# Placement of the gain, bias and sink preparation within the q/k/v projection loop, on the tensor and vector engines

A Trainium2 kernel in raw Bass, reviewed for correctness before it was run.

## The reference

~~~python
import jax, jax.numpy as jnp
from jax import lax
import numpy as np
D_MODEL = 1024
BATCH = 1
SEQ = 512
DEPTH = 1
PLE_DIM = 256
POOL_GROUPS = 4
POOL_GROUP_DIM = 128
POOL_WINDOWS = (2, 4, 8, 16)
POOL_DIM = POOL_GROUPS * POOL_GROUP_DIM
N_HEADS = 8
N_KV_HEADS = 2
HEAD_DIM = 64
Q_GROUP = N_HEADS // N_KV_HEADS
Q_DIM = N_HEADS * HEAD_DIM
KV_DIM = N_KV_HEADS * HEAD_DIM
WINDOW = 128
ATTN_BLOCK = 128
IN_DIM = POOL_DIM + Q_DIM + 2 * KV_DIM
N_EXPERTS = 64
N_EXPERT_GROUPS = 8
TOPK_GROUPS = 4
TOP_K = 8
EXPERT_DIM = 256
SHARED_DIM = 256
ROUTED_SCALE = 2.5
MOE_BLOCK = 256
EPS = 1e-6
kernel_name = "hybrid_pool_swa_moe_block"
def rmsnorm(x, g):
    xf = x.astype(jnp.float32)
    xf = xf * lax.rsqrt(jnp.mean(xf * xf, axis=-1, keepdims=True) + EPS)
    return xf.astype(x.dtype) * g
def alibi_slopes(n_heads):
    return jnp.asarray(2.0 ** (-8.0 * (np.arange(n_heads) + 1) / n_heads), dtype=jnp.float32)
def pool_mixer(u, w_mix, scale):
    B, S, _ = u.shape
    uf = u.astype(jnp.float32).reshape(B, S, POOL_GROUPS, POOL_GROUP_DIM)
    cs = jnp.concatenate([jnp.zeros((B, 1, POOL_GROUPS, POOL_GROUP_DIM), jnp.float32),
                          jnp.cumsum(uf, axis=1)], axis=1)
    t = jnp.arange(S)
    outs = []
    for g, w in enumerate(POOL_WINDOWS):
        lo = jnp.maximum(t + 1 - w, 0)
        window_sum = cs[:, 1:, g] - cs[:, lo, g]
        count = jnp.minimum(t + 1, w).astype(jnp.float32)[None, :, None]
        outs.append(window_sum / count - uf[:, :, g])
    pooled = jnp.stack(outs, axis=2).astype(u.dtype)
    mixed = jnp.einsum('bsgc,gcd->bsgd', pooled, w_mix)
    return mixed.reshape(B, S, POOL_DIM) * scale
def swa_attention(q, k, v, q_gain, k_gain, sinks):
    B, S, _ = q.shape
    nb = S // ATTN_BLOCK
    q = rmsnorm(q.reshape(B, S, N_HEADS, HEAD_DIM), q_gain)
    k = rmsnorm(k.reshape(B, S, N_KV_HEADS, HEAD_DIM), k_gain)
    v = v.reshape(B, S, N_KV_HEADS, HEAD_DIM)
    qb = q.reshape(B, nb, ATTN_BLOCK, N_KV_HEADS, Q_GROUP, HEAD_DIM).astype(jnp.float32)
    def band(t):
        tb = t.reshape(B, nb, ATTN_BLOCK, N_KV_HEADS, HEAD_DIM)
        prev = jnp.concatenate([jnp.zeros_like(tb[:, :1]), tb[:, :-1]], axis=1)
        return jnp.concatenate([prev, tb], axis=2).astype(jnp.float32)
    kw, vw = band(k), band(v)
    scores = jnp.einsum('bnqkgd,bnskd->bnkgqs', qb, kw) * (HEAD_DIM ** -0.5)
    i = jnp.arange(ATTN_BLOCK)[:, None]
    j = jnp.arange(2 * ATTN_BLOCK)[None, :]
    dist = (ATTN_BLOCK + i - j)
    in_window = (dist >= 0) & (dist < WINDOW)
    key_exists = (jnp.arange(nb)[:, None] > 0) | (jnp.arange(2 * ATTN_BLOCK)[None, :] >= ATTN_BLOCK)
    mask = in_window[None] & key_exists[:, None, :]
    slopes = alibi_slopes(N_HEADS).reshape(N_KV_HEADS, Q_GROUP)
    scores = scores - slopes[:, :, None, None] * dist.astype(jnp.float32)
    scores = jnp.where(mask[None, :, None, None], scores, -jnp.inf)
    sink = sinks.astype(jnp.float32).reshape(N_KV_HEADS, Q_GROUP)[None, None, :, :, None, None]
    m = jnp.maximum(jnp.max(scores, axis=-1, keepdims=True), sink)
    e = jnp.exp(scores - m)
    probs = e / (jnp.sum(e, axis=-1, keepdims=True) + jnp.exp(sink - m))
    out = jnp.einsum('bnkgqs,bnskd->bnqkgd', probs, vw)
    return out.reshape(B, S, Q_DIM).astype(q.dtype)
def swiglu(x, wg, wu, wd):
    return (jax.nn.silu(x @ wg) * (x @ wu)) @ wd
def route(h, w_router, bias):
    T = h.shape[0]
    scores = jax.nn.sigmoid(h.astype(jnp.float32) @ w_router.astype(jnp.float32))
    choice = scores + bias.astype(jnp.float32)
    grp = choice.reshape(T, N_EXPERT_GROUPS, N_EXPERTS // N_EXPERT_GROUPS)
    grp_score = lax.top_k(grp, 2)[0].sum(-1)
    _, top_groups = lax.top_k(grp_score, TOPK_GROUPS)
    gmask = jax.nn.one_hot(top_groups, N_EXPERT_GROUPS, dtype=jnp.float32).sum(1) > 0
    emask = jnp.repeat(gmask, N_EXPERTS // N_EXPERT_GROUPS, axis=1)
    _, idx = lax.top_k(jnp.where(emask, choice, -jnp.inf), TOP_K)
    w = jnp.take_along_axis(scores, idx, axis=1)
    w = w / (jnp.sum(w, axis=-1, keepdims=True) + 1e-20) * ROUTED_SCALE
    return idx, w
def routed_experts(h, idx, w, w_gate, w_up, w_down):
    T, D = h.shape
    A = T * TOP_K
    e_flat = idx.reshape(A).astype(jnp.int32)
    tok_flat = (jnp.arange(A, dtype=jnp.int32) // TOP_K)
    w_flat = w.reshape(A)
    order = jnp.argsort(e_flat)
    e_sorted = e_flat[order]
    counts = jnp.bincount(e_flat, length=N_EXPERTS).astype(jnp.int32)
    start = jnp.cumsum(counts) - counts
    padded = (counts + MOE_BLOCK - 1) // MOE_BLOCK * MOE_BLOCK
    pend = jnp.cumsum(padded)
    pstart = pend - padded
    dest = pstart[e_sorted] + (jnp.arange(A, dtype=jnp.int32) - start[e_sorted])
    n_blocks = -(-A // MOE_BLOCK) + N_EXPERTS
    P = n_blocks * MOE_BLOCK
    tok_buf = jnp.full((P,), T, jnp.int32).at[dest].set(tok_flat[order])
    w_buf = jnp.zeros((P,), jnp.float32).at[dest].set(w_flat[order])
    block_e = jnp.minimum(jnp.searchsorted(pend, jnp.arange(n_blocks, dtype=jnp.int32) * MOE_BLOCK,
                                           side='right'), N_EXPERTS - 1)
    h_pad = jnp.concatenate([h, jnp.zeros((1, D), h.dtype)], axis=0)
    def body(acc, xs):
        tok, wt, e = xs
        y = swiglu(h_pad[tok], w_gate[e], w_up[e], w_down[e])
        return acc.at[tok].add(y.astype(jnp.float32) * wt[:, None]), None
    acc, _ = lax.scan(body, jnp.zeros((T + 1, D), jnp.float32),
                      (tok_buf.reshape(n_blocks, MOE_BLOCK), w_buf.reshape(n_blocks, MOE_BLOCK), block_e))
    return acc[:T].astype(h.dtype)
def setup_inputs(seed: int = 0) -> dict:
    key = jax.random.key(seed)
    ks = jax.random.split(key, 32)
    f32 = jnp.float32
    L, D = DEPTH, D_MODEL
    def nrm(k, shape, fan_in):
        return jax.random.normal(k, shape, f32) * (fan_in ** -0.5)
    def gain(k, shape):
        return 1.0 + 0.05 * jax.random.normal(k, shape, f32)
    return {
        "x": jax.random.normal(ks[0], (BATCH, SEQ, D), f32),
        "p": jax.random.normal(ks[1], (DEPTH, BATCH, SEQ, PLE_DIM), f32),
        "g_mix": gain(ks[2], (L, D)),
        "w_in": nrm(ks[3], (L, D, IN_DIM), D),
        "w_pool_mix": nrm(ks[4], (L, POOL_GROUPS, POOL_GROUP_DIM, POOL_GROUP_DIM), POOL_GROUP_DIM),
        "pool_scale": gain(ks[5], (L, POOL_DIM)),
        "w_branch_a": nrm(ks[6], (L, POOL_DIM, D), POOL_DIM),
        "q_gain": gain(ks[7], (L, HEAD_DIM)),
        "k_gain": gain(ks[8], (L, HEAD_DIM)),
        "attn_sinks": 0.5 * jax.random.normal(ks[9], (L, N_HEADS), f32),
        "w_branch_b": nrm(ks[10], (L, Q_DIM, D), Q_DIM),
        "w_gate": nrm(ks[11], (L, D, 2 * D), D),
        "b_gate": 0.1 * jax.random.normal(ks[12], (L, 2 * D), f32),
        "w_out": nrm(ks[13], (L, D, D), D),
        "g_ffn": gain(ks[14], (L, D)),
        "w_router": nrm(ks[15], (L, D, N_EXPERTS), D),
        "router_bias": 0.01 * jax.random.normal(ks[16], (L, N_EXPERTS), f32),
        "w_exp_gate": nrm(ks[17], (L, N_EXPERTS, D, EXPERT_DIM), D),
        "w_exp_up": nrm(ks[18], (L, N_EXPERTS, D, EXPERT_DIM), D),
        "w_exp_down": nrm(ks[19], (L, N_EXPERTS, EXPERT_DIM, D), EXPERT_DIM),
        "w_sh_gate": nrm(ks[20], (L, D, SHARED_DIM), D),
        "w_sh_up": nrm(ks[21], (L, D, SHARED_DIM), D),
        "w_sh_down": nrm(ks[22], (L, SHARED_DIM, D), SHARED_DIM),
        "g_ple": gain(ks[23], (L, D)),
        "w_ple_gate": nrm(ks[24], (L, D, D), D),
        "w_ple_proj": nrm(ks[25], (L, PLE_DIM, D), PLE_DIM),
        "g_ple_post": gain(ks[26], (L, D)),
    }
def reference(x, p, g_mix, w_in, w_pool_mix, pool_scale, w_branch_a, q_gain, k_gain, attn_sinks,
              w_branch_b, w_gate, b_gate, w_out, g_ffn, w_router, router_bias, w_exp_gate, w_exp_up,
              w_exp_down, w_sh_gate, w_sh_up, w_sh_down, g_ple, w_ple_gate, w_ple_proj, g_ple_post):
    B, S, D = x.shape
    T = B * S
    for i in range(DEPTH):
        h = rmsnorm(x, g_mix[i])
        u = h @ w_in[i]
        u_pool = u[..., :POOL_DIM]
        q = u[..., POOL_DIM:POOL_DIM + Q_DIM]
        k = u[..., POOL_DIM + Q_DIM:POOL_DIM + Q_DIM + KV_DIM]
        v = u[..., POOL_DIM + Q_DIM + KV_DIM:]
        y_a = pool_mixer(u_pool, w_pool_mix[i], pool_scale[i]) @ w_branch_a[i]
        y_b = swa_attention(q, k, v, q_gain[i], k_gain[i], attn_sinks[i]) @ w_branch_b[i]
        gates = jax.nn.sigmoid(h @ w_gate[i] + b_gate[i])
        merged = gates[..., :D] * y_a + gates[..., D:] * y_b
        x = x + merged @ w_out[i]
        h2 = rmsnorm(x, g_ffn[i]).reshape(T, D)
        idx, wts = route(h2, w_router[i], router_bias[i])
        moe = routed_experts(h2, idx, wts, w_exp_gate[i], w_exp_up[i], w_exp_down[i]) \
            + swiglu(h2, w_sh_gate[i], w_sh_up[i], w_sh_down[i])
        x = x + moe.reshape(B, S, D)
        ple_gate = jax.nn.sigmoid(rmsnorm(x, g_ple[i]) @ w_ple_gate[i])
        x = x + ple_gate * rmsnorm(p[i] @ w_ple_proj[i], g_ple_post[i])
    return x
_drawn_inputs = setup_inputs
def setup_inputs(seed=0):
    import zlib
    import numpy as np
    out = dict(_drawn_inputs(seed))
    spreads = {}
    factors = {'g_ple': 8.0, 'g_ple_post': 3.059}
    for name, (base, spread) in spreads.items():
        noise = np.random.default_rng([zlib.crc32(name.encode()), seed]).standard_normal(out[name].shape)
        drawn = base * np.exp(spread * noise) if base else spread * noise
        out[name] = __import__('jax').numpy.asarray(drawn.astype(out[name].dtype))
    for name, factor in factors.items():
        out[name] = (out[name] * factor).astype(out[name].dtype)
    return out
~~~

## The kernel before

This version passed the check below.

Parts that the change does not touch are left out, as marked.

~~~python
from contextlib import ExitStack
import numpy as np
import concourse.bass as bass
from concourse import mybir
ALU = mybir.AluOpType
ACT = mybir.ActivationFunctionType
AX_X = mybir.AxisListType.X
F32 = mybir.dt.float32
BF16 = mybir.dt.bfloat16
U32 = mybir.dt.uint32
P = 128
T = 512
NT = T // P
D = 1024
KD = D // P
POOL_WINDOWS = (2, 4, 8, 16)
NG = len(POOL_WINDOWS)
PAD = 16
NH, NKV, DH = 8, 2, 64
QD, KVD = NH * DH, NKV * DH
WINDOW = 128
PLE = 256
NE, NEG, EPG = 64, 8, 8
TOPG, TOPK = 4, 8
FE = 256
ROUTED_SCALE = 2.5
EPS = 1e-6
BIG = 3.0e38
CAP = 96
DUMP = T
ACC_ROWS = T + P
ROUNDS = -(-T // CAP)
SLOTS = 12
UNIT = 2048
UNROLL = SLOTS // 3
AHEAD = UNROLL - 1
TURNS = NE // UNROLL
NVEC = 22
LCOL = 6
CHUNK = 8
C_ID, C_SLT, C_ONE = 0, P, 2 * P
C_IOTA = 3 * P
C_IOTA8 = C_IOTA + CAP
C_TILE = C_IOTA8 + 8
C_P = C_TILE + NT
C_NDUMP = C_P + 1
C_IC = C_NDUMP + 1
C_ALL = C_IC + NG * PAD
# ... lines 49 to 74 left out
DENSE = ["q0", "q1", "kv", "pool0", "pool1"] + [f"gate{c}" for c in range(8)] + \
    ["wa0", "wb0", "wa1", "wb1"] + [f"out{c}" for c in range(4)] + ["shg", "shu", "ple", "shd"]
DENSE_SLOT = [u % 8 for u in range(17)] + [1, 2, 3, 4, 5, 6, 7, 8]
DENSE_AT = {name: n for n, name in enumerate(DENSE)}
N_DENSE = len(DENSE)
EXPERT_SLOT = [9, 0, 3, 6]
TAIL_SLOT = [9, 10, 11, 0]
def uses_before(slot, unit):
    return sum(1 for n in range(unit) if DENSE_SLOT[n] == slot)
USES = [uses_before(s, N_DENSE) for s in range(SLOTS)]
def build(nc, t, acc, h2_dram, out):
    ctx = ExitStack()
    with ctx:
        def sb(name, shape, dt=F32):
            return ctx.enter_context(nc.sbuf_tensor(name, shape, dt))
        def sem(name):
            return ctx.enter_context(nc.semaphore(name))
# ... lines 92 to 134 left out
        NR = NT * NE
# ... lines 136 to 143 left out
        LM = NR * LCOL // 2
# ... lines 145 to 152 left out
        O_SLOT = 3
# ... lines 154 to 164 left out
        ps = ctx.enter_context(nc.psum_tensor("ps", [P, 8 * 512], F32))
# ... lines 166 to 172 left out
        ssq_done, rstd_ready, rows_ready = sem("ssq_done"), sem("rstd_ready"), sem("rows_ready")
        hT_ps, hT_ready = sem("hT_ps"), sem("hT_ready")
        vec_ps, vec_ready = sem("vec_ps"), sem("vec_ready")
        qkv_ps, q_copied, kv_copied = sem("qkv_ps"), sem("q_copied"), sem("kv_copied")
# ... lines 177 to 223 left out
        def unit_source(name):
            w_in = t["w_in"][0].rearrange("(p k) n -> p k n", k=KD)
            c0 = {"q0": 512, "q1": 768, "kv": 1024, "pool0": 0, "pool1": 256}
            if name in c0:
                return w_in[:, :, c0[name]:c0[name] + 256]
            n = int(name[-1]) if name[-1].isdigit() else 0
            if name.startswith("gate"):
                return t["w_gate"][0].rearrange("(p k) n -> p k n", k=KD)[:, :, n * 256:(n + 1) * 256]
            if name[:2] in ("wa", "wb"):
                w = t["w_branch_a" if name[1] == "a" else "w_branch_b"][0]
                return w.rearrange("(k p) n -> p k n", p=P)[:, :, n * 512:(n + 1) * 512]
            if name.startswith("out"):
# ... lines 236 to 339 left out
        def _(pool):
# ... lines 341 to 434 left out
            for e in range(NE - UNROLL, NE):
                if e + AHEAD < NE:
                    move(e, e % UNROLL)
                    n_staged += 2
                else:
                    if e + 1 < NE:
                        stage_index(1, e + 1, (e + 1) % UNROLL)
# ... lines 442 to 468 left out
        def _(act):
# ... lines 470 to 481 left out
            def exps(n):
                act.wait_ge(negmax_ready, n + 1)
                o = P if n == 0 else 0
                for h in range(NH):
                    nc.scalar.activation(score[:, h, o:], score[:, h, o:], ACT.Exp, bias=smx[:, 1, h:h + 1],
# ... lines 487 to 518 left out
            def ple_copy(i):
                act.wait_ge(ple_ps, i + 1)
                b = 2 if i % 2 == 0 else 4
                nc.scalar.activation(pp[:, i, :], bank(b, 2), ACT.Square,
                                     accum_out=st[:, 2, i:i + 1]).then_inc(act_step, 1)
# ... lines 524 to 551 left out
                                     scale=slot_w[0:CAP, bass.ds(e, 1)]).then_inc(y_ready, 1)
            act.wait_ge(list_ready, 1)
            act.wait_ge(h2_stored, 16 * NT)
            act.wait_ge(shdown_ps, 2 * NT)
            rows_hi(0, 0)
            silu(0, 0)
            rows_hi(1, 1)
            silu(1, 1)
            rows_hi(2, 2)
            weigh(0, 0)
            for e in range(2, UNROLL):
                silu(e, e % 2)
                rows_hi(e + 1, e + 1)
                weigh(e - 1, e - 1)
            with act.Fori(1, TURNS - 1) as turn:
                for j in range(UNROLL):
                    e = turn * UNROLL + j
                    silu(e, j % 2)
                    rows_hi(e + 1, j + 1)
                    act.wait_ge(added, 16 * (e - 3))
                    weigh(e - 1, (j - 1) % UNROLL)
            for e in range(NE - UNROLL, NE):
                silu(e, e % 2)
                if e + 1 < NE:
                    rows_hi(e + 1, e + 1)
                act.wait_ge(added, 16 * (e - 3))
                weigh(e - 1, (e - 1) % UNROLL)
            act.wait_ge(added, 16 * (NE - 3))
            weigh(NE - 1, (NE - 1) % UNROLL)
            def o_start(j):
                act.wait_ge(added, 16 * NE)
            def o_scalar(e, n, j):
                act.wait_ge(o_over, n + 1)
                act.wait_ge(o_hgT_ps, 2 * n + 2)
                nc.scalar.activation(hgT[0][:, 4:8, :], bank(1)[:, 0:4 * CAP].rearrange("p (k n) -> p k n", k=4),
                                     ACT.Copy).then_inc(o_hgT_hi, 1)
                act.wait_ge(o_gu_ps, n + 1)
                nc.scalar.activation(esilu[0][0:CAP, :], bank(2)[0:CAP, 0:FE], ACT.Silu).then_inc(o_silu, 1)
                act.wait_ge(o_y_ps, n + 1)
                nc.scalar.activation(yrow[0][0:CAP, :], bank(6, 2)[0:CAP, :], ACT.Copy,
                                     scale=o_lst[0:CAP, LCOL + 1:LCOL + 2]).then_inc(o_y, 1)
            further_rounds(act, o_start, o_scalar)
            act.wait_ge(experts_done, 1)
            for i in range(NT):
                act.dma_start(xrow[:, i, :], acc_rows[i]).then_inc(x2_loaded[i], 16)
            for i in range(NT):
                act.wait_ge(x2_loaded[i], 16)
                nc.scalar.activation(rows[:, i, :], xrow[:, i, :], ACT.Square,
                                     accum_out=st[:, 0, 8 + i:9 + i]).then_inc(ssq3_done, 1)
            for i in range(NT):
                for half in range(2):
                    act.wait_ge(final_ps, 2 * i + half + 1)
                    if i >= 2:
                        act.wait_ge(out_ready, i - 1)
                    nc.scalar.activation(sgate[i % 2][:, half * 512:(half + 1) * 512], bank(half), ACT.Sigmoid
                                         ).then_inc(sgate_ready, 1)
        @block.vector
        def _(dve):
            n_step = [0]
            def link(ins):
                n_step[0] += 1
                ins.then_inc(dve_step, 1)
                dve.wait_ge(dve_step, n_step[0])
            def first_rows(i):
                dve.wait_ge(rstd_ready, i + 1)
                nc.vector.tensor_scalar(rows[:, i, :], xrow[:, i, :], st[:, 0, i:i + 1], None, ALU.mult
                                        ).then_inc(rows_ready, 1)
            def first_T(i):
                for half in range(2):
                    dve.wait_ge(hT_ps, 2 * i + half + 1)
                    if i == 0 and half == 0:
                        dve.wait_ge(gmix_loaded, 16)
                    nc.vector.tensor_tensor(
                        actT[:, 4 * half:4 * half + 4, i * P:(i + 1) * P],
                        bank(2 * i + half).rearrange("p (k n) -> p k n", k=4),
                        gcol[:, 0, 4 * half:4 * half + 4].unsqueeze(2).broadcast_to([P, 4, P]), ALU.mult
                    ).then_inc(hT_ready, 1)
            for i in range(NT):
                first_rows(i)
                if i:
                    first_T(i - 1)
            first_T(NT - 1)
            nc.vector.tensor_copy(triT[:, :], cst[:, C_SLT:C_SLT + P])
            nc.vector.tensor_copy(oneT[:, :], cst[:, C_ONE:C_ONE + P])
            def qk_transposed(i):
                dve.wait_ge(qkT_ps, i + 1)
                b = 4 + 2 * (i % 2)
                cols = slice(i * P, (i + 1) * P)
                nc.vector.tensor_scalar(qT[:, :, cols], bank(b).rearrange("p (a n) -> p a n", a=4),
                                        vecT[:, 20:21], None, ALU.mult)
                nc.vector.tensor_scalar(kT[:, :, cols], bank(b + 1)[:, 0:2 * P].rearrange("p (a n) -> p a n", a=2),
                                        vecT[:, 21:22], None, ALU.mult).then_inc(qkT_ready, 1)
            NQK = NH + NKV
            for i in range(NT):
                dve.wait_ge(qkv_ps, 2 * i + 2)
                nc.vector.tensor_copy(rows[:, i, QD:QD + 2 * KVD], bank(2 * (i % 2) + 1)[:, 0:2 * KVD]
                                      ).then_inc(kv_copied, 1)
                dve.wait_ge(kv_copied, i + 1)
                dve.wait_ge(q_copied, i + 1)
                qk = rows[:, i, 0:QD + KVD]
                link(nc.vector.tensor_tensor(qsq, qk, qk, ALU.mult))
                nc.vector.tensor_reduce(st[:, 3, 0:NQK], qsq.rearrange("p (h d) -> p h d", h=NQK), AX_X, ALU.add
                                        ).then_inc(qk_ssq, 1)
                dve.wait_ge(qk_rstd, i + 1)
                qk3 = qk.rearrange("p (h d) -> p h d", h=NQK)
                for kv in range(NKV):
                    nc.vector.tensor_scalar(
                        rows[:, i, 768 + kv * P:768 + (kv + 1) * P].rearrange("p (c d) -> p c d", c=2),
                        qk3[:, NH + kv, :].unsqueeze(1).broadcast_to([P, 2, DH]),
                        st[:, 3, NH + kv:NH + kv + 1], None, ALU.mult)
                nc.vector.tensor_tensor(qk3[:, 0:NH, :], qk3[:, 0:NH, :],
                                        st[:, 3, 0:NH].unsqueeze(2).broadcast_to([P, NH, DH]), ALU.mult
                                        ).then_inc(qk_normed, 1)
                if i < NT - 1:
                    dve.wait_ge(qk_normed, i + 1)
                if i == 0:
                    dve.wait_ge(vec_ps, 1)
                    nc.vector.tensor_copy(vecT[:, :], bank(7)[:, 0:NVEC]).then_inc(vec_ready, 1)
                    nc.vector.tensor_copy(sink[:, :].rearrange("p (kv par half) -> p kv par half", kv=2, par=2),
                                          sink_in[:, :].rearrange("p (kv half par) -> p kv par half", kv=2, half=2)
                                          ).then_inc(dve_step, 1)
                    n_step[0] += 1
                else:
                    qk_transposed(i - 1)
            qk_transposed(NT - 1)
            def softmax_scores(n):
                o = P if n == 0 else 0
                if n == 0:
                    dve.wait_ge(bias_loaded, 16)
                else:
                    dve.wait_ge(probT_ps, 4 * n)
                for b in range(4):
                    dve.wait_ge(score_ps, 4 * n + b + 1)
                    nc.vector.scalar_tensor_tensor(
                        score[:, 2 * b:2 * b + 2, o:],
                        bank(2 + b).rearrange("p (h k) -> p h k", h=2)[:, :, o:], DH ** -0.5,
                        bias_t[:, 2 * b:2 * b + 2, o:], ALU.mult, ALU.add).then_inc(score_read, 1)
                dve.wait_ge(score_read, 4 * n + 4)
                link(nc.vector.tensor_reduce(smx[:, 0, :], score[:, :, o:], AX_X, ALU.max))
                link(nc.vector.tensor_tensor(smx[:, 0, :], smx[:, 0, :], sink[:, :], ALU.max))
                nc.vector.tensor_tensor(smx[:, 3, :], sink[:, :], smx[:, 0, :], ALU.subtract)
                nc.vector.tensor_scalar(smx[:, 1, :], smx[:, 0, :], -1.0, None, ALU.mult).then_inc(negmax_ready, 1)
            def softmax_divide(n):
                o = P if n == 0 else 0
                dve.wait_ge(exp_done, n + 1)
                link(nc.vector.tensor_tensor(smx[:, 5, :], smx[:, 2, :], smx[:, 4, :], ALU.add))
                link(nc.vector.reciprocal(smx[:, 6, :], smx[:, 5, :]))
                nc.vector.tensor_tensor(score[:, :, o:], score[:, :, o:],
                                        smx[:, 6, :].unsqueeze(2).broadcast_to([P, NH, 2 * P - o]), ALU.mult
                                        ).then_inc(prob_ready, 1)
            def prob_transposed(n):
                o = 2 * P if n == 0 else 0
                if n:
                    dve.wait_ge(attn_ps, n)
                for b in range(4):
                    dve.wait_ge(probT_ps, 4 * n + b + 1)
                    nc.vector.tensor_copy(probT[:, b, o:], bank(6 + b % 2)[:, o:]).then_inc(probT_ready, 1)
            def attn_copy(n):
                dve.wait_ge(attn_ps, n + 1)
                nc.vector.tensor_copy(qT[:, :, n * P:(n + 1) * P], bank(6).rearrange("p (a n) -> p a n", a=4)
                                      ).then_inc(attn_ready, 1)
            softmax_scores(0)
            for n in range(NT):
                softmax_divide(n)
                prob_transposed(n)
                if n + 1 < NT:
                    softmax_scores(n + 1)
                attn_copy(n)
            for m in range(KD):
                b = 2 + 2 * (m % 2)
                dve.wait_ge(branch_ps, m + 1)
                dve.wait_ge(gates_ready, 2 * m + 2)
                nc.vector.tensor_tensor(gates[:, m, :], gates[:, m, :], bank(b), ALU.mult).then_inc(dve_step, 1)
                nc.vector.tensor_tensor(gates[:, KD + m, :], gates[:, KD + m, :], bank(b + 1), ALU.mult
                                        ).then_inc(dve_step, 1)
                n_step[0] += 2
                dve.wait_ge(dve_step, n_step[0])
                nc.vector.tensor_tensor(gates[:, m, :], gates[:, m, :], gates[:, KD + m, :], ALU.add
                                        ).then_inc(merged_ready, 1)
            dve.wait_ge(dump_stored, 16)
            def residual(i):
                for half in range(2):
                    dve.wait_ge(x1_ps, 2 * i + half + 1)
                    xs = xrow[:, i, half * 512:(half + 1) * 512]
                    nc.vector.tensor_tensor(xs, xs, bank(half), ALU.add).then_inc(x1_ready, 1)
            def second_rows(i):
                if i == 0:
                    dve.wait_ge(gffn_loaded, 16)
                dve.wait_ge(rstd2_ready, i + 1)
                dve.wait_ge(x1_ready, 2 * i + 2)
                nc.vector.scalar_tensor_tensor(rows[:, i, :], xrow[:, i, :], st[:, 1, i:i + 1], gffn,
                                               ALU.mult, ALU.mult).then_inc(h2_ready, 1)
            def second_T(i):
                for half in range(2):
                    dve.wait_ge(h2T_ps, 2 * i + half + 1)
                    nc.vector.tensor_copy(actT[:, 4 * half:4 * half + 4, i * P:(i + 1) * P],
                                          bank(2 + 2 * (i % 2) + half).rearrange("p (k n) -> p k n", k=4)
                                          ).then_inc(h2T_ready, 1)
            residual(0)
            residual(1)
            second_rows(0)
            residual(2)
            second_T(0)
            second_rows(1)
            residual(3)
            second_T(1)
            second_rows(2)
            second_rows(3)
            second_T(2)
            for j in range(2):
                dve.wait_ge(pT_ps, j + 1)
                nc.vector.tensor_copy(pT[:, j, :], bank(6 + j)).then_inc(pT_ready, 1)
            second_T(3)
            def ple_scale(i):
                if i == 0:
                    dve.wait_ge(gpost_loaded, 16)
                dve.wait_ge(ple_rstd, i + 1)
                nc.vector.scalar_tensor_tensor(pp[:, i, :], pp[:, i, :], st[:, 2, i:i + 1], gpost,
                                               ALU.mult, ALU.mult).then_inc(ple_ready, 1)
            dve.wait_ge(scores_ready, 1)
            dve.wait_ge(rbias_loaded, 16)
            link(nc.vector.tensor_tensor(choice.rearrange("p (i e) -> p i e", i=NT),
                                         r_sc.rearrange("p (i e) -> p i e", i=NT),
                                         rbias.unsqueeze(1).broadcast_to([P, NT, NE]), ALU.add))
            g84 = repl
            G3 = NT * NEG
            for n in range(G3):
                nc.vector.max(g84[:, n * EPG:(n + 1) * EPG], choice[:, n * EPG:(n + 1) * EPG]
                              ).then_inc(dve_step, 1)
            n_step[0] += G3
            dve.wait_ge(dve_step, n_step[0])
            g3 = g84.rearrange("p (g s) -> p g s", s=EPG)
            gsum = small[:, 0:G3]
            gsort = small[:, G3:G3 + NEG]
            link(nc.vector.tensor_tensor(gsum, g3[:, :, 0], g3[:, :, 1], ALU.add))
            gm = masked[:, 0:G3]
            gix = masked[:, G3:G3 + NEG].bitcast(U32)
            gixf = masked[:, 2 * G3:2 * G3 + NEG]
# ... lines 790 to 873 left out
            L = lists_sb[0:CAP]
# ... lines 875 to 915 left out
                dve.wait_ge(added, 16 * NE)
                dve.wait_ge(o_over, (j - 1) * NE + 1)
                dve.wait_ge(o_iota_ready, j)
                nc.vector.tensor_scalar(o_iota[:, :], o_iota[:, :], float(CAP), None, ALU.add
                                        ).then_inc(o_iota_ready, 1)
            def o_vector(e, n, j):
                dve.wait_ge(o_over, n + 1)
                dve.wait_ge(o_iota_ready, j + 1)
                nc.vector.tensor_tensor(o_place, o_iota[:, :].unsqueeze(1).broadcast_to([P, NT, CAP]),
                                        rank3[:, :, bass.ds(e, 1)].broadcast_to([P, NT, CAP]), ALU.is_equal
                                        ).then_inc(o_place_ready, 1)
                steps = [0]
                def o_link(ins):
                    steps[0] += 1
                    ins.then_inc(o_step, 1)
                    dve.wait_ge(o_step, n * 5 + steps[0])
                L = o_lst[0:CAP, :]
                dve.wait_ge(o_list_ps, n + 1)
                o_link(nc.vector.tensor_copy(L[:, 0:LCOL], bank(5)[0:CAP, 0:LCOL]))
                row, weight, empty = (L[:, LCOL + c:LCOL + c + 1] for c in range(3))
                o_link(nc.vector.scalar_tensor_tensor(row, L[:, 2:3], float(P), L[:, 1:2], ALU.mult, ALU.add))
                o_link(nc.vector.tensor_tensor(weight, L[:, 3:4], L[:, 4:5], ALU.add))
                o_link(nc.vector.tensor_tensor(weight, weight, L[:, 5:6], ALU.add))
                o_link(nc.vector.tensor_scalar(empty, L[:, 0:1], -1.0, cst[0:CAP, C_NDUMP:C_NDUMP + 1],
                                               ALU.add, ALU.mult))
                nc.vector.tensor_tensor(o_ix[0:CAP, :], row, empty, ALU.add).then_inc(o_list_ready, 1)
                dve.wait_ge(o_hgT_ps, 2 * n + 1)
                nc.vector.tensor_copy(hgT[0][:, 0:4, :], bank(0)[:, 0:4 * CAP].rearrange("p (k n) -> p k n", k=4)
                                      ).then_inc(o_hgT_lo, 1)
                dve.wait_ge(o_silu, n + 1)
                nc.vector.tensor_tensor(eact[0][0:CAP, :], esilu[0][0:CAP, :], bank(2)[0:CAP, FE:2 * FE],
                                        ALU.mult).then_inc(o_act, 1)
                dve.wait_ge(o_actT_ps, n + 1)
                nc.vector.tensor_copy(eactT[0], bank(4)[:, 0:2 * CAP].rearrange("p (j n) -> p j n", j=2)
                                      ).then_inc(o_actT, 1)
            further_rounds(dve, o_start, o_vector)
            def third_rows(i):
                dve.wait_ge(rstd3_ready, i + 1)
                nc.vector.tensor_scalar(rows[:, i, :], xrow[:, i, :], st[:, 0, 8 + i:9 + i], None, ALU.mult
                                        ).then_inc(rows3_ready, 1)
            def third_T(i):
                for half in range(2):
                    dve.wait_ge(h3T_ps, 2 * i + half + 1)
                    nc.vector.tensor_tensor(
                        actT[:, 4 * half:4 * half + 4, i * P:(i + 1) * P],
                        bank(2 + 2 * (i % 2) + half).rearrange("p (k n) -> p k n", k=4),
                        gcol[:, 1, 4 * half:4 * half + 4].unsqueeze(2).broadcast_to([P, 4, P]), ALU.mult
                    ).then_inc(h3T_ready, 1)
            def result(i):
                dve.wait_ge(sgate_ready, 2 * i + 2)
                link(nc.vector.tensor_tensor(sgate[i % 2], sgate[i % 2], pp[:, i, :], ALU.mult))
                nc.vector.tensor_tensor(xrow[:, i, :], xrow[:, i, :], sgate[i % 2], ALU.add).then_inc(out_ready, 1)
            dve.wait_ge(ple_ready, NT)
            for i in range(NT):
                third_rows(i)
                if i:
                    third_T(i - 1)
            third_T(NT - 1)
            for i in range(NT):
                result(i)
        @block.tensor
        def _(pe):
            mm = nc.tensor.matmul
            def loaded(u):
                u = DENSE_AT[u]
                pe.wait_ge(slot_loaded[DENSE_SLOT[u]], 16 * (uses_before(DENSE_SLOT[u], u) + 1))
            def strided_T(src, i, b0, width, done):
                v = src.rearrange("p (q k) -> p k q", k=KD)
                for half in range(2):
                    for k in range(4):
                        last = nc.tensor.transpose(bank(b0 + half)[:, k * width:(k + 1) * width],
                                                   v[0:width, 4 * half + k, :], ident[0:width, 0:width])
                    last.then_inc(done, 1)
            pe.wait_ge(cst_loaded, 16)
            for i in range(NT):
                pe.wait_ge(rows_ready, i + 1)
                strided_T(rows[:, i, :], i, 2 * i, P, hT_ps)
            qv = pair_view(DENSE_SLOT[DENSE_AT["q0"]])
            kvv = unit_view(DENSE_SLOT[DENSE_AT["kv"]], KD)
            def qkv(i):
                pe.wait_ge(hT_ready, 2 * i + 2)
                if i == 0:
                    loaded("q0")
                    loaded("q1")
                if i == 1:
                    pe.wait_ge(hT_ready, 4)
                if i >= 2:
                    pe.wait_ge(q_copied, i - 1)
                    pe.wait_ge(kv_copied, i - 1)
                for k in range(KD):
                    last = mm(bank(2 * (i % 2)), actT[:, k, i * P:(i + 1) * P], qv[:, k], start=(k == 0),
                              stop=(k == KD - 1))
                last.then_inc(qkv_ps, 1)
                if i == 0:
                    loaded("kv")
                for k in range(KD):
                    last = mm(bank(2 * (i % 2) + 1)[:, 0:256], actT[:, k, i * P:(i + 1) * P], kvv[:, k],
                              start=(k == 0), stop=(k == KD - 1))
                last.then_inc(qkv_ps, 1)
            def qk_T(i):
                pe.wait_ge(qk_normed, i + 1)
                pe.wait_ge(hT_ready, 2 * NT)
                b = 4 + 2 * (i % 2)
                if i == 1:
                    pe.wait_ge(vec_ready, 1)
                if i >= 2:
                    pe.wait_ge(qkT_ready, i - 1)
                for a in range(4):
                    nc.tensor.transpose(bank(b)[:, a * P:(a + 1) * P], rows[:, i, a * P:(a + 1) * P], ident)
                for a in range(2):
                    last = nc.tensor.transpose(bank(b + 1)[:, a * P:(a + 1) * P],
                                               rows[:, i, 768 + a * P:768 + (a + 1) * P], ident)
                last.then_inc(qkT_ps, 1)
            for i in range(NT):
                qkv(i)
                if i == 0:
                    pe.wait_ge(hT_ready, 2 * NT)
                    pe.wait_ge(small_loaded, 16 * 9)
                    nc.tensor.transpose(bank(7)[:, 0:NVEC], vecs[:, :], ident[0:NVEC, 0:NVEC]).then_inc(vec_ps, 1)
                else:
                    qk_T(i - 1)
            for g in range(NG):
                u = f"pool{g // 2}"
                loaded(u)
                w = unit_view(DENSE_SLOT[DENSE_AT[u]], KD)
                pe.wait_ge(q_copied, NT)
                pe.wait_ge(kv_copied, NT)
                for k in range(KD):
                    last = mm(bank(g), w[:, k, (g % 2) * P:(g % 2 + 1) * P], actT[:, k, :], start=(k == 0),
                              stop=(k == KD - 1))
                last.then_inc(pool_ps, 1)
                if g == 1:
                    qk_T(NT - 1)
            def gate_tile(m):
                u = f"gate{m // 2}"
                loaded(u)
                w = unit_view(DENSE_SLOT[DENSE_AT[u]], KD)
                if m < 2:
                    pe.wait_ge(upool_ready, m + 1)
                else:
                    pe.wait_ge(gate_copied, m - 1)
                for k in range(KD):
                    last = mm(bank(m % 2), w[:, k, (m % 2) * P:(m % 2 + 1) * P], actT[:, k, :], start=(k == 0),
                              stop=(k == KD - 1))
                last.then_inc(gate_ps, 1)
            def scores(n):
                pe.wait_ge(qkT_ready, NT)
                if n:
                    pe.wait_ge(score_read, 4 * n)
                else:
                    pe.wait_ge(upool_ready, NG)
                o = P if n == 0 else 0
                for kv in range(NKV):
                    for par in range(2):
                        b = kv * 2 + par
                        for half in range(2):
                            last = mm(bank(2 + b)[:, half * 256 + o:half * 256 + 256],
                                      qT[64 * par:64 * par + 64, kv * 2 + half, n * P:(n + 1) * P],
                                      kT[64 * par:64 * par + 64, kv, n * P - P + o:(n + 1) * P],
                                      start=True, stop=True)
                        last.then_inc(score_ps, 1)
            def probs_T(n):
                pe.wait_ge(prob_ready, n + 1)
                for b in range(4):
                    if n == 0 and b < 2:
                        pe.wait_ge(qkT_ready, NT)
                    elif b < 2:
                        pe.wait_ge(attn_ready, n)
                    else:
                        pe.wait_ge(probT_ready, 4 * n + b - 1)
                    for kb in range(1 if n == 0 else 0, 2):
                        for half in range(2):
                            last = nc.tensor.transpose(
                                bank(6 + b % 2)[:, kb * 256 + half * P:kb * 256 + (half + 1) * P],
                                score[:, 2 * b + half, kb * P:(kb + 1) * P], ident)
                    last.then_inc(probT_ps, 1)
            def attend(n):
                pe.wait_ge(probT_ready, 4 * n + 4)
                first = 1 if n == 0 else 0
                for kv in range(NKV):
                    for par in range(2):
                        b = kv * 2 + par
                        for kb in range(first, 2):
                            last = mm(bank(6)[64 * par:64 * par + 64, kv * 256:(kv + 1) * 256],
                                      rows[:, n - 1 + kb, QD + KVD + kv * DH:QD + KVD + (kv + 1) * DH],
                                      probT[:, b, kb * 256:(kb + 1) * 256], start=(kb == first), stop=(kb == 1))
                last.then_inc(attn_ps, 1)
            def mix():
                for g in range(NG):
                    pe.wait_ge(pooled_ready, g + 1)
                    pe.wait_ge(score_read, 4 * NT)
                    mm(bank(2 + g), mixw[:, g, :], pooled[:, g, :], start=True, stop=True).then_inc(mix_ps, 1)
            scores(0)
            gate_tile(0)
            gate_tile(1)
            for n in range(NT):
                probs_T(n)
                if n + 1 < NT:
                    scores(n + 1)
                gate_tile(2 + 2 * n)
                attend(n)
                gate_tile(3 + 2 * n)
            for m in range(10, 14):
                gate_tile(m)
            mix()
            gate_tile(14)
            gate_tile(15)
            for hf in range(2):
                loaded(f"wa{hf}")
                loaded(f"wb{hf}")
                wa = unit_view(DENSE_SLOT[DENSE_AT[f"wa{hf}"]], 4)
                wb = unit_view(DENSE_SLOT[DENSE_AT[f"wb{hf}"]], 4)
                for mi in range(4):
                    m = hf * 4 + mi
                    b = 2 + 2 * (m % 2)
                    pe.wait_ge(mixed_ready, NG)
                    pe.wait_ge(attn_ready, NT)
                    if m >= 2:
                        pe.wait_ge(merged_ready, m - 1)
                    for k in range(4):
                        mm(bank(b), wa[:, k, mi * P:(mi + 1) * P], mixedT[:, k, :], start=(k == 0), stop=(k == 3))
                    for k in range(4):
                        last = mm(bank(b + 1), wb[:, k, mi * P:(mi + 1) * P], qT[:, k, :], start=(k == 0),
                                  stop=(k == 3))
                    last.then_inc(branch_ps, 1)
            def out_proj(i):
                pe.wait_ge(merged_ready, KD)
                pe.wait_ge(gate_copied, 2 * KD)
                for half in range(2):
                    if i == 0:
                        loaded(f"out{2 * half}")
                        loaded(f"out{2 * half + 1}")
                    else:
                        pe.wait_ge(x1_ready, 2 * i - 1 + half)
                    w = pair_view(DENSE_SLOT[DENSE_AT[f"out{2 * half}"]])
                    for k in range(KD):
# ... lines 1152 to 1172 left out
            def ple_proj(i):
                b = 2 if i % 2 == 0 else 4
                if i == 0:
                    pe.wait_ge(pT_ready, 2)
                    loaded("ple")
                if i < 2:
                    pe.wait_ge(h2T_ready, 2 * NT if i else 2 * NT - 2)
                else:
                    pe.wait_ge(ple_copied, i - 1)
                w = unit_view(DENSE_SLOT[DENSE_AT["ple"]], 2)
# ... lines 1183 to 1314 left out
            with pe.Fori(1, TURNS - 1) as turn:
                for j in range(UNROLL):
# ... lines 1317 to 1319 left out
                    def prev_uses(s):
                        return (turn + (USES[s] + (0 if j == 0 else 1))) * 16
                    g_next = (turn + ((j + 1) // UNROLL + 1)) * 16
                    step(e, j, uses, prev_uses, turn, g_next)
# ... lines 1324 to 1385 left out
_INS = ["x", "p", "g_mix", "w_in", "w_pool_mix", "pool_scale", "w_branch_a", "q_gain", "k_gain", "attn_sinks",
        "w_branch_b", "w_gate", "b_gate", "w_out", "g_ffn", "w_router", "router_bias", "w_exp_gate", "w_exp_up",
        "w_exp_down", "w_sh_gate", "w_sh_up", "w_sh_down", "g_ple", "w_ple_gate", "w_ple_proj", "g_ple_post"]
def program(nc, args, out):
    h2 = nc.dram_tensor("h2_rows", (T, D), F32, kind="Internal").ap()
    acc = nc.dram_tensor("accumulator", (ACC_ROWS, D), F32, kind="Internal").ap()
    build(nc, args, acc, h2, out)
def kernel(**inputs):
# ... lines 1394 to 1400 left out
    for name, a in data.items():
        arrays[f"in_{name}"] = a
        args[name] = nc.dram_tensor(f"in_{name}", a.shape, mybir.dt.from_np(a.dtype), kind="ExternalInput").ap()
    out = nc.dram_tensor("out", data["x"].shape, F32, kind="ExternalOutput").ap()
# ... lines 1405 to 1408 left out
~~~

## The change

The change moves the transpose of the packed small vectors (`vecs` to bank 7) and its copy to `vecT` one trip later in the per-tile q/k/v loop. The tensor engine no longer stops after `qkv(0)` for all eight first-norm transposes and nine small loads. It goes straight on to `qkv(1)` and `qk_T(0)`. The vector engine makes `vecT` and the reordered `sink` in trip 1, just before the first transposed q/k tile needs the gains.

~~~diff
--- before.py
+++ after.py
@@ -663,16 +663,16 @@
                                         st[:, 3, 0:NH].unsqueeze(2).broadcast_to([P, NH, DH]), ALU.mult
                                         ).then_inc(qk_normed, 1)
                 if i < NT - 1:
                     dve.wait_ge(qk_normed, i + 1)
-                if i == 0:
+                if i == 1:
                     dve.wait_ge(vec_ps, 1)
                     nc.vector.tensor_copy(vecT[:, :], bank(7)[:, 0:NVEC]).then_inc(vec_ready, 1)
                     nc.vector.tensor_copy(sink[:, :].rearrange("p (kv par half) -> p kv par half", kv=2, par=2),
                                           sink_in[:, :].rearrange("p (kv half par) -> p kv par half", kv=2, half=2)
                                           ).then_inc(dve_step, 1)
                     n_step[0] += 1
-                else:
+                if i:
                     qk_transposed(i - 1)
             qk_transposed(NT - 1)
             def softmax_scores(n):
                 o = P if n == 0 else 0
@@ -1027,14 +1027,13 @@
                                                rows[:, i, 768 + a * P:768 + (a + 1) * P], ident)
                 last.then_inc(qkT_ps, 1)
             for i in range(NT):
                 qkv(i)
-                if i == 0:
-                    pe.wait_ge(hT_ready, 2 * NT)
+                if i:
+                    qk_T(i - 1)
+                if i == 1:
                     pe.wait_ge(small_loaded, 16 * 9)
                     nc.tensor.transpose(bank(7)[:, 0:NVEC], vecs[:, :], ident[0:NVEC, 0:NVEC]).then_inc(vec_ps, 1)
-                else:
-                    qk_T(i - 1)
             for g in range(NG):
                 u = f"pool{g // 2}"
                 loaded(u)
                 w = unit_view(DENSE_SLOT[DENSE_AT[u]], KD)
~~~

## The check

The check is the build for the chip, then a run in the instruction-level simulator with its race detector on. The run must end, and the outputs must be finite and agree with the reference within bounds. The ways it can end:

A. it passes
B. a data race: two accesses to the same memory (SBUF, PSUM or DRAM) that nothing orders, a PSUM bank conflict among them
C. a semaphore race: a wait that different increments can meet, or an increment or clear that is not ordered with a wait and can change what the wait sees
D. deadlock or hang: instructions wait on each other for ever, whether the build finds the cycle, the simulator stops, or the run times out
E. NaN or inf turns up in an output or on the way
F. wrong values: finite, but they differ from the reference by more than the check allows
G. a read of memory that was never written or still holds another tile's data, or an access out of bounds
H. the build refuses the kernel: no space, an operand or instruction that the hardware rules do not allow, or a check of the builder such as low-precision accumulation
I. the chip stops the program with an error

## The review, before the run

**PE order.** The new order is `qkv(0)`, `qkv(1)`, `qk_T(0)`, vecs transpose, `qkv(2)`, `qk_T(1)`, and so on.

**Bank 7.**
- `strided_T` for tile 3 fills banks 6 and 7, and DVE reads them in `first_T(3)`.
- The removed `pe.wait_ge(hT_ready, 2 * NT)` guarded that reuse. `qk_T(0)` contains the same wait and now precedes the vecs transpose, so the bank is free.
- The next writer is `qk_T(1)` (banks 6 and 7), behind `pe.wait_ge(vec_ready, 1)`. Safe.

**Banks 0 to 5.**
- `qkv(1)` writes banks 2 and 3 after `hT_ready` 4, which is `first_T(1)` finished with them. Losing the wait for 8 does no harm.
- `qkv(2)` waits for `q_copied` and `kv_copied` at 1.
- `qk_T(0)` uses banks 4 and 5 after `hT_ready` 8, and `qk_T(2)` waits for `qkT_ready` 1. Safe.

**Deadlock.**
- DVE trip 0 needs only `qkv_ps` 2, `q_copied` 1 and `qk_rstd` 1 from the other engines, and gives `qk_normed` 1.
- PE then runs `qk_T(0)` and raises `vec_ps`.
- DVE trip 1 needs `qkv_ps` 4, already issued, and gives `qk_normed` 2. It then meets `vec_ps` 1 and raises `vec_ready`, which `qk_T(1)` awaits. There is no cycle in the code shown. An ACT or Pool wait on `vec_ready` inside its own q loop is hidden, but unlikely.

**Counts.** `vec_ps` and `vec_ready` are still raised once. The sink copy still adds one to `dve_step` and to `n_step`, so later `link` waits agree. `sink_in` is covered through `small_loaded` and `vec_ps`.

**`sink`.** Its first reader is in `softmax_scores(0)`, after `link` waits whose count includes the sink copy. Safe.

**`vecT` on DVE: the least trusted place.** In trip 1 the instructions now run:
1. `dve.wait_ge(qk_normed, 2)`
2. `dve.wait_ge(vec_ps, 1)`
3. `tensor_copy(vecT[:, :], bank(7)[:, 0:NVEC]).then_inc(vec_ready, 1)`
4. sink `tensor_copy` with `then_inc(dve_step, 1)`
5. in `qk_transposed(0)`, `dve.wait_ge(qkT_ps, 1)`
6. `tensor_scalar(qT..., vecT[:, 20:21], ...)`, then the kT one with `vecT[:, 21:22]`

Steps 3 and 6 are a write and a read of the same SBUF bytes on one engine. The waits at 1 and 2 come before the write. The wait at 5 cannot order it either: PE raises `qkT_ps` to 1 in `qk_T(0)`, before it issues the vecs transpose, so that value depends on nothing that follows the copy. DVE waits for neither `vec_ready` nor the new `dve_step` value before step 6. The `n_step[0] += 1` only records the count.

In the old order the copy stood in trip 0. Before `qk_transposed(0)` read it, trip 1 waited for `kv_copied` 2, for `dve_step` through `link`, and for `qk_normed` 2. All of these are raised by DVE instructions later than the copy. Those waits ordered the read incidentally, and the move drops every one of them.

The Trainium skill's VectorE page says the drain does not make a same-engine read after write safe, and names a `[P,1]` scalar operand read stale as a measured case. It also says that one intervening DVE op removed the effect on silicon, and the small sink copy stands in between. That may keep the values right, but it is not a semaphore edge. This kernel waits even across longer gaps: `second_rows(0)` waits for `x1_ready` 2 though `residual(1)` stands between, and `dve.wait_ge(ple_ready, NT)` precedes the tail. A race detector should report `vecT`. A `dve.wait_ge(vec_ready, 1)` before `qk_transposed(0)` would close it.

**`vecT` on other engines.** No such reader is visible in the change. Their waits on `vec_ready` would be unaffected.

**Numerics, shapes, dtypes.** Unchanged.

Chances: A 0.14, B 0.78, C 0.01, D 0.03, E 0.01, F 0.02, G 0.01, H 0.00, I 0.00.

Forecast: B

## The result

The version failed with a data race.

~~~text
RaceCondition: Single-core race (core 0)
READ(vecT) without proper synchronization with prior op WRITE(vecT) which is DVE instruction #27, but this READ is only synchronized with DVE instructions through #26.
Prior Instruction I-1170 : DVE TensorCopy wait:S[vec_ps]>=1 out=[dt.float32@vecT_set:[[22, 128], [1, 22]]] in=[dt.float32@ps_set+3584:[[4096, 128], [1, 22]]]  update:S[vec_ready]++1
Current Instruction I-1173 : DVE TensorScalarPtr wait:S[qkT_ps]>=1 out=[dt.float32@qT_set:[[2048, 128], [512, 4], [1, 128]]] in=[dt.float32@ps_set+2048:[[4096, 128], [1, 512]], dt.float32@vecT_set+20:[[22, 128], [1, 1]]] op0=AluOpType.mult reverse0=False op1=AluOpType.bypass reverse1=False apply_transpose=False is_tensor_scalar_addr=False is_scalar_tensor_tensor=False is_tensor_tensor_scan=False negate_second_output=False 
~~~

## The repair

A later version passed the same check. Against the failing version:

~~~diff
--- before.py
+++ after.py
@@ -629,18 +629,20 @@
             for i in range(NT):
                 first_rows(i)
                 if i:
                     first_T(i - 1)
             first_T(NT - 1)
             nc.vector.tensor_copy(triT[:, :], cst[:, C_SLT:C_SLT + P])
             nc.vector.tensor_copy(oneT[:, :], cst[:, C_ONE:C_ONE + P])
             def qk_transposed(i):
                 dve.wait_ge(qkT_ps, i + 1)
+                if i == 0:
+                    dve.wait_ge(vec_ready, 1)
                 b = 4 + 2 * (i % 2)
                 cols = slice(i * P, (i + 1) * P)
                 nc.vector.tensor_scalar(qT[:, :, cols], bank(b).rearrange("p (a n) -> p a n", a=4),
                                         vecT[:, 20:21], None, ALU.mult)
                 nc.vector.tensor_scalar(kT[:, :, cols], bank(b + 1)[:, 0:2 * P].rearrange("p (a n) -> p a n", a=2),
                                         vecT[:, 21:22], None, ALU.mult).then_inc(qkT_ready, 1)
             NQK = NH + NKV
             for i in range(NT):
                 dve.wait_ge(qkv_ps, 2 * i + 2)
~~~

## Why

The fault is on the vector engine. In trip 1 it writes `vecT` with `nc.vector.tensor_copy(vecT[:, :], bank(7)[:, 0:NVEC]).then_inc(vec_ready, 1)`, and `qk_transposed(0)` then reads `vecT[:, 20:21]` as a scalar operand. No wait between the two depends on the copy.

The message can be counted out. The `block.vector` code issues these instructions, numbered from 1:

- #1–#12: four `first_rows` and eight `first_T` multiplies.
- #13–#14: the `triT` and `oneT` copies.
- #15–#20, trip 0: the `rows` copy, the `qsq` product, the reduction, two `kv` scalings and the q scaling with `then_inc(qk_normed, 1)`.
- #21–#26, trip 1: the same six.
- #27, trip 1: the `vecT` copy.
- #28, trip 1: the `sink` copy.
- #29, trip 1: the `qT` `tensor_scalar`.

This agrees with the tool. The write is "DVE instruction #27", and the read is "only synchronized with DVE instructions through #26". #26 is the trip 1 q scaling, which the engine has waited for at `dve.wait_ge(qk_normed, i + 1)` with i = 1. That wait stands before the copy.

The wait printed on the read is `S[qkT_ps]>=1`. It cannot cover #27. The tensor engine raises `qkT_ps` to 1 at the end of `qk_T(0)` and only afterwards, in the same trip, transposes `vecs` and raises `vec_ps`. The copy itself waits for `vec_ps`, so `qkT_ps` at 1 says nothing about it.

Before the change the copy ran in trip 0, as #21, with the `sink` copy as #22. Trip 1 then issued #23–#28 and waited on `kv_copied`, `dve_step` and `qk_normed`. The last wait synchronised the engine through #28, which covered #21. The order came from waits meant for other data, and the move put the write after all of them.

Of the four transposed tiles, only tile 0, handled in trip 1, is exposed. For tile 1, `qk_T(1)` has `if i == 1:` `pe.wait_ge(vec_ready, 1)` before it raises `qkT_ps` to 2, so `dve.wait_ge(qkT_ps, 2)` covers the copy through the tensor engine. The `kT` instruction of `qk_transposed(0)`, which reads `vecT[:, 21:22]`, had the same gap. The message shown names the `qT` read.

The repair adds `if i == 0:` and `dve.wait_ge(vec_ready, 1)` inside `qk_transposed`, before both reads. `vec_ready` is raised by #27 itself, so reaching 1 means that copy has completed. This is a real ordering edge and a cure, not a way of quieting the check. Later tiles follow in the same stream and need no further wait. It adds no deadlock: the increment comes from an earlier instruction of the same engine, and neither that copy's own wait, for the `vecs` transpose, nor the `qk_normed` wait before it depends on `qk_transposed(0)`.

Both added lines belong to the cure, and the repair changes nothing else. The tensor-engine hunk stayed as it was and the later version passed, so dropping `pe.wait_ge(hT_ready, 2 * NT)` and moving the `vecs` transpose do not fail this check. The failing run does not show what values the outputs would have had.

## On a chip

Not settled. The skill's VectorE page measures on trn2 that a `[P,1]` result used as the very next operation's scalar, with no semaphore, is read stale, and that one intervening vector operation removed the effect. Here the small `sink` copy lies between, so right values are likely, but they would rest on timing and nothing shown measures this exact sequence.

## The review in hindsight

The review was right, and its list of the trip 1 instructions decided it. It placed the write at step 3 and the read at step 6, and for each wait it asked whether the semaphore depends on the copy. "The waits at 1 and 2 come before the write" and "PE raises `qkT_ps` to 1 in `qk_T(0)`, before it issues the vecs transpose" closed every path. It also explained why the old placement passed, and it named the wait that the repair uses.

It did not take the intervening `sink` copy as an excuse, although the skill page made that tempting.

One small weakness did not affect the outcome. "`sink_in` is covered through `small_loaded` and `vec_ps`" is stated flatly, although which loads the count of nine includes is in lines left out. The passing run raised no objection there.

## What to carry to other kernels

When a write is moved later in a loop, list the waits that used to stand between it and its first reader on the same engine, and check that one of them still stands between the two and that its awaited value is still raised by the write or by a later compute instruction of that engine, directly or through a chain of waits (a later DMA's completion does not always cover an earlier DMA). Program order on the vector engine did not satisfy this race detector, even with another instruction in between. A wait on another engine's semaphore helps only if that raise itself comes after the write, directly or through a chain of waits. Here the cure was a wait on the semaphore that the write already raised.
